# Transformer block: three-branch gated attention, gated convolution, convolutional gated feed-forward

A Trainium2 kernel in Tile, and a series of changes to it. Each change is traced through the code, then its result is given.

The kernel runs one transformer block over 512 tokens of width 1024, with most large matmuls done as three products of float32r high and low parts. `Stream` loads weight tiles on the sync queue into three `raw` slots and splits them, ScalarE for the high part and VectorE or GpSimd for the low part, into tiles, nearly all in four `ring` slots, that `W.next` hands out in the order of `items`. A startup under `tc.manual_schedule()` loads `xT`, `xt` and the bias rows and projects the values and first keys. The attention part loop then alternates scores, softmax, transposes and value products with steps of a filler generator that holds the remaining projections, the compression network and the convolution. PSUM is divided into eight one-bank slots (three `mm`, two `sc`, two `pt`, one `o`), and Tile orders all accesses from the tiles that each instruction reads and writes.

## The kernel

This version passes the check below.

~~~python
import math
from contextlib import ExitStack
from itertools import chain
import numpy as np
import concourse.bass as bass
import concourse.tile as tile
from concourse import mybir
from concourse._compat import with_exitstack
from concourse.masks import make_identity
F32 = mybir.dt.float32
F32R = mybir.dt.float32r
AF = mybir.ActivationFunctionType
ALU = mybir.AluOpType
AX = mybir.AxisListType
S = 512
D = 1024
P = 128
NT = S // P
KT = D // P
HD = 64
NH = 8
NG = 2
NB = 32
NCMP = 31
DFF = 2816
NF = DFF // P
EPS = 1e-6
BIG = 1e30
TRV, OLD, PTAP = 3, 1, ()
CB = lambda m, s, p: s
CS = lambda n, i, g, bs: i > 0 and g == 1 and bs[0] == 0
FEXP, FIN = 1.0, 0.5
NWARM, NB1, PRB = 13, 8, 3
LOADS = "T0 w T1 T2 w T3 T4 T5 w v T6 T7 w w x0 x1 x2 x3 s0 w s1"
POOL_LO = {f"c1_{c}" for c in range(0, 8, 2)} | {"v1"}
T_TILES = 20
def f32(ap):
    return ap.bitcast(F32)
class Stream:
    def __init__(self, nc, raw, ring, items, loads=3, splits=2):
        self.nc, self.raw, self.ring, self.items = nc, raw, ring, items
        self.loads, self.splits = loads, splits
        self.raws, self.tiles = [], []
        self.at = 0
        self.pool_lo = set()
        self.other = {}
    def _load(self):
        n = len(self.raws)
        src, cols, name = self.items[n][:3]
        t = self.raw.tile([P, 1024], F32, tag="raw", name=f"raw_{name}")
        self.nc.sync.dma_start(t[:, :cols], src)
        self.raws.append(t)
    def _split(self):
        n = len(self.tiles)
        _, cols, name = self.items[n][:3]
        pool, tag, bufs = self.other.get(name, (self.ring, "ring", None))
        t = pool.tile([P, 2, 1024], F32R, tag=tag, bufs=bufs, name=f"w_{name}")
        self.nc.scalar.activation(t[:, 0, :cols], self.raws[n][:, :cols], AF.Copy)
        eng = self.nc.gpsimd if name in self.pool_lo else self.nc.vector
        eng.tensor_tensor(t[:, 1, :cols], self.raws[n][:, :cols], f32(t[:, 0, :cols]),
                                     op=ALU.subtract)
        self.tiles.append(t)
    def ahead(self, splits, loads):
        last = len(self.items)
        while len(self.tiles) < min(self.at + splits, last):
            while len(self.raws) <= len(self.tiles):
                self._load()
            self._split()
        while len(self.raws) < min(self.at + loads, last):
            self._load()
    def next(self, ahead=None):
        ahead = self.splits if ahead is None else ahead
        self.ahead(1, 1)
        t = self.tiles[self.at]
        self.at += 1
        self.ahead(ahead, ahead + self.loads)
        return t
@with_exitstack
def block_kernel(ctx: ExitStack, tc: tile.TileContext, a, out):
    nc = tc.nc
    MM = nc.tensor.matmul
    act = nc.scalar.activation
    const = ctx.enter_context(tc.tile_pool(name="const", bufs=1))
    rawp = ctx.enter_context(tc.tile_pool(name="rawp", bufs=3))
    ringp = ctx.enter_context(tc.tile_pool(name="ringp", bufs=4))
    hpool = ctx.enter_context(tc.tile_pool(name="hpool", bufs=1))
    ps = ctx.enter_context(tc.tile_pool(name="ps", bufs=1, space=bass.MemoryType.PSUM))
    dram = ctx.enter_context(tc.tile_pool(name="dram", bufs=1, space=bass.MemoryType.DRAM))
    def bank(tag, bufs, name):
        return ps.tile([P, 512], F32, tag=tag, bufs=bufs, name=name)
    mm_bank = lambda name: bank("mm", 3, name)
    sc_bank = lambda name: bank("sc", 2, name)
    pt_bank = lambda name: bank("pt", 2, name)
    o_bank = lambda name: bank("o", 1, name)
    def split(hi, lo, src):
        act(hi, src, AF.Copy)
        nc.vector.tensor_tensor(lo, src, f32(hi), op=ALU.subtract)
    VK = [0, 2, 5, KT]
    items = [(a["w_v"][:, 280 * VK[n]:280 * VK[n + 1]], 280 * (VK[n + 1] - VK[n]), f"v{n}") for n in range(3)]
    wt = lambda n, name: (a["w_t"][n].rearrange("p k c -> p (k c)"), 1024, name)
    c1 = lambda c: (a["w_c1"][c].rearrange("p l c -> p (l c)"), 1024, f"c1_{c}")
    items += [wt(2, "k0"), wt(3, "k1"), wt(4, "q0"), wt(5, "q1"), wt(0, "c0"), wt(1, "c1")]
    items += [c1(0), c1(1), wt(6, "q2"), c1(2), c1(3), wt(7, "q3")] + [c1(c) for c in range(4, 8)]
    items += [wt(n, f"t{n}") for n in range(8, T_TILES)]
    OK = [4, 5, 6, 7, 0, 1, 2, 3]
    items += [(a["w_o"][k * P:(k + 1) * P, :], 1024, f"o{k}") for k in OK]
    UP = [m + h * NF for m in range(NF) for h in range(2)]
    items += [(a["w_u"][m].rearrange("p k c -> p (k c)"), 1024, f"u{m}") for m in UP]
    items += [(a["w_d"][f * P:(f + 1) * P, :], 1024, f"d{f}") for f in range(NF)]
    W = Stream(nc, rawp, ringp, items)
    W.pool_lo |= POOL_LO
    def mm3(dst, wh, wl, xh, xl, first, last):
        MM(dst, wh, xh, start=first, stop=False)
        MM(dst, wh, xl, start=False, stop=False)
        MM(dst, wl, xh, start=False, stop=last)
    opool_cm = tc.tile_pool(name="opool", bufs=2)
    opool = opool_cm.__enter__()
    ph1_cm = tc.tile_pool(name="ph1", bufs=1)
    ph1 = ph1_cm.__enter__()
    def r16(name, dt=F32):
        return ph1.tile([P, 4096], dt, tag="r16", bufs=3, name=name)
    def t2(name):
        return ph1.tile([P, 520], F32, tag="t2", bufs=3, name=name)
    startup = tc.manual_schedule()
    startup.__enter__()
    first = const.tile([P, 1], F32, name="first")
    nc.vector.memset(first, 0.0)
    act(first, first, AF.Exp)
    gT = const.tile([P, KT], F32, name="gT")
    nc.sync.dma_start(gT, a["g_mix_pre"])
    xT = r16("xT").rearrange("p (k s) -> p k s", k=KT)
    xt = r16("xt").rearrange("p (t d) -> p t d", t=NT)
    oh = t2("oh")
    relT = const.tile([NB, NH], F32, name="relT")
    nc.sync.dma_start(oh[:NB, :S], a["onehot"])
    nc.sync.dma_start(relT, a["relT"])
    zero = ph1.tile([P, S], F32R, tag="pth", bufs=2, name="zero")
    nc.vector.memset(f32(zero), 0.0)
    wu = mm_bank("wu")
    for n in range(NWARM):
        MM(wu, zero[:, :P], zero, start=n == 0, stop=n == NWARM - 1)
        if n == NB1:
            pb = mm_bank("pb")
            MM(pb[:NH, :], relT, oh[:NB, :S], start=True, stop=True)
    vec = t2("vec")
    act(vec[:NH, :S], pb[:NH, :], AF.Copy, scale=-1.0)
    vbig = ph1.tile([NH, P], F32, tag="gz", bufs=1, name="vbig")
    nc.gpsimd.memset(vbig, BIG)
    vd = dram.tile([NH, 640], F32, name="vd")
    vrows = [dram.tile([P, 4 * 640], F32, name=f"vrows{n}") for n in range(2)]
    for what in LOADS.split():
        if what == "w":
            W.ahead(0, len(W.raws) + 1)
        elif what == "v":
            nc.sync.dma_start(vd[:, :S], vec[:NH, :S])
            nc.sync.dma_start(vd[:, S:], vbig)
        elif what[0] == "s":
            n = int(what[1])
            nc.sync.dma_start(vrows[n], bass.AP(tensor=vd.tensor, offset=vd.offset + n * 4 * 640,
                                                ap=[[0, P], [1, 4 * 640]]))
        elif what[0] == "T":
            k = int(what[1])
            nc.sync.dma_start(xT[:, k, :], a["xT"][k * P:(k + 1) * P, :])
        else:
            t = int(what[1])
            nc.sync.dma_start(xt[:, t, :], a["x"][t * P:(t + 1) * P, :])
    mhalf = const.tile([P, 1], F32, name="mhalf")
    nc.gpsimd.memset(mhalf, -0.5)
    ident = const.tile([P, P], F32, name="ident")
    make_identity(nc, ident)
    zc = [ph1.tile([P, NH, 32], F32, name=f"zc{n}") for n in range(2)]
    bd = ph1.tile([P, 2, 4, P], F32R, name="bd")
    for z in zc:
        nc.gpsimd.memset(z, 0.0)
    nc.gpsimd.memset(f32(bd), 0.0)
    G = const.tile([P, NT, 24], F32, name="G")
    KC = const.tile([P, 2, NG, 32], F32R, name="KC")
    VC = const.tile([P, NG, 2, HD], F32R, name="VC")
    def rstd_of(sa, sb, name):
        r = const.tile([P, 1], F32, tag="rstd", bufs=4, name=name)
        if sb is None:
            nc.gpsimd.tensor_scalar(r, sa, 1.0, EPS, op0=ALU.mult, op1=ALU.add)
        else:
            nc.gpsimd.tensor_scalar(r, sa, sb, EPS, op0=ALU.add, op1=ALU.add)
        nc.gpsimd.tensor_tensor(r, r, mhalf, op=ALU.pow)
        return r
    def stat(name):
        return const.tile([P, 2], F32, tag="stat", bufs=8, name=name)
    hT = hpool.tile([P, 2, KT, S], F32R, name="hT", tag="hT")
    def transposes(t, q, src, name):
        tr = pt_bank(f"tr_{name}_{t}_{q}")
        for k in range(4):
            nc.tensor.transpose(tr[:, k * P:(k + 1) * P],
                                src[:, (4 * q + k) * P:(4 * q + k + 1) * P], ident)
        return tr.rearrange("p (k c) -> p k c", k=4)
    def split_turned(dst, t, q, tr):
        split(dst[:, 0, 4 * q:4 * q + 4, t * P:(t + 1) * P], dst[:, 1, 4 * q:4 * q + 4, t * P:(t + 1) * P], tr)
    def transposed(dst, t, src, name):
        for q in range(2):
            split_turned(dst, t, q, transposes(t, q, src, name))
    V2 = ph1.tile([P, NT, 2, NG, 2, HD], F32R, name="V2")
    R = const.tile([P, 2, NT], F32, name="R")
    Rb = ph1.tile([P, S], F32, name="Rb")
    ones = ph1.tile([P, P], F32, tag="ptl", bufs=2, name="ones")
    nc.gpsimd.memset(ones, 1.0)
    pvs = [o_bank("pv0"), sc_bank("pv1"), sc_bank("pv2"), pt_bank("pv3")]
    wv = []
    for k in range(KT):
        act(hT[:, 0, k, :], xT[:, k, :], AF.Copy, scale=gT[:, k:k + 1])
        nc.vector.scalar_tensor_tensor(hT[:, 1, k, :], xT[:, k, :], gT[:, k:k + 1], f32(hT[:, 0, k, :]),
                                       op0=ALU.mult, op1=ALU.subtract)
        if k == 6:
            W.ahead(1, 1)
        if k in VK:
            wv.append(W.next(0))
        w, kk = wv[-1], k - VK[len(wv) - 1]
        mv = w[:, :, kk * 280:kk * 280 + 280]
        for t in range(NT):
            pv, tok = pvs[t][:, :280], slice(t * P, (t + 1) * P)
            MM(pv, hT[:, 0, k, tok], mv[:, 0], start=k == 0, stop=False)
            MM(pv, hT[:, 1, k, tok], mv[:, 0], start=False, stop=False)
            MM(pv, hT[:, 0, k, tok], mv[:, 1], start=False, stop=k == KT - 1)
    dgs = ph1.tile([P, S], F32, tag="pth", bufs=2, name="dgs")
    def square1(t):
        ss = stat(f"ss_{t}")
        act(xt[:, t, :], xt[:, t, :], AF.Square, scale=1.0 / 32.0, accum_out=ss[:, 0:1])
        nc.gpsimd.tensor_scalar(ss[:, 0:1], ss[:, 0:1], 1.0, EPS, op0=ALU.mult, op1=ALU.add)
        nc.gpsimd.tensor_tensor(R[:, 0, t:t + 1], ss[:, 0:1], mhalf, op=ALU.pow)
        nc.vector.tensor_scalar(dgs[:, t * P:(t + 1) * P], ident, R[:, 0, t:t + 1], None, op0=ALU.mult)
    def proj_steps(p, w, k0=0, k1=KT):
        for k in range(k0, k1):
            c = slice(k * P, (k + 1) * P)
            mm3(p, w[:, 0, c], w[:, 1, c], hT[:, 0, k, :], hT[:, 1, k, :], k == 0, k == KT - 1)
            yield
    def proj(name, ahead=None):
        p = mm_bank(f"pp_{name}")
        for _ in proj_steps(p, W.next(ahead)):
            pass
        return p
    W.ahead(2, 3)
    for t in range(NT):
        square1(t)
    W.ahead(3, 3)
    pk = [proj("k0", 0), proj("k1", 0)]
    pq = pt_bank("pp_q0")
    wq = W.next(0)
    W.ahead(1, 2)
    for _ in proj_steps(pq, wq, 0, PRB):
        pass
    prb = mm_bank("prb")
    MM(prb, ones, dgs, start=True, stop=True)
    act(Rb, prb, AF.Copy)
    for _ in proj_steps(pq, wq, PRB, KT):
        pass
    nc.vector.tensor_scalar(R[:, 1], R[:, 0], -1.0, None, op0=ALU.mult)
    U = r16("U").rearrange("p (h u) -> p h u", h=NH)
    for n, v in enumerate(vrows):
        nc.sync.dma_start(U[:, 4 * n:4 * n + 4, :], bass.AP(tensor=v.tensor, offset=v.offset + P - 1,
                                                            ap=[[4 * 640 - 1, P], [640, 4], [1, S]]))
    def v_out(t):
        pv = pvs[t]
        r = R[:, 0, t:t + 1]
        src = pv[:, :256].rearrange("p (b d) -> p b d", d=HD)
        v2 = V2[:, t].rearrange("p b g s d -> p (b g) s d")
        act(v2[:, :, 0, :], src, AF.Copy, scale=r)
        nc.vector.scalar_tensor_tensor(v2[:, :, 1, :], src, r, f32(v2[:, :, 0, :]), op0=ALU.mult, op1=ALU.subtract)
        e = const.tile([P, 24], F32, tag="ge", bufs=2, name=f"ge_{t}")
        act(e, pv[:, 256:280], AF.Exp, scale=R[:, 1, t:t + 1])
        nc.vector.tensor_scalar(e, e, 1.0, None, op0=ALU.add)
        nc.vector.reciprocal(G[:, t, :], e)
    startup.__exit__(None, None, None)
    convw = const.tile([P, 4, 3], F32, name="convw")
    ffnw = const.tile([P, 2 * NF, 3], F32, name="ffnw")
    peT = const.tile([P, 2, 16], F32, name="peT")
    nc.sync.dma_start(peT, a["pe"])
    nc.sync.dma_start(convw, a["conv_w"])
    nc.sync.dma_start(ffnw, a["ffn_w"])
    rmask = const.tile([P, 1], F32, name="rmask")
    nc.gpsimd.memset(rmask, 1.0)
    nc.gpsimd.memset(rmask[:NCMP], 0.0)
    def normed(p, name):
        t = t2(name)[:, :S]
        nc.vector.tensor_tensor(t, p, Rb, op=ALU.mult)
        return t
    KK = r16("KK", F32R).rearrange("p (g s j b c) -> p g s j b c", g=NG, s=2, j=NT, b=2)
    for b in range(2):
        t = normed(pk[b], f"kt{b}")
        for g in range(NG):
            own = slice(g * HD, (g + 1) * HD)
            oth = slice((1 - g) * HD, (2 - g) * HD)
            src = t[own, :].rearrange("p (j c) -> p j c", j=NT)
            split(KK[own, g, 0, :, b, :], KK[own, g, 1, :, b, :], src)
            nc.sync.dma_start(f32(KK[oth, g, :, :, b, :]), f32(KK[own, g, :, :, b, :]))
    for t in range(NT):
        v_out(t)
    Q2 = r16("Q2", F32R).rearrange("p (h t) -> p h t", h=NH)
    def queries(qa, p):
        p = normed(p, f"qt{qa}")
        for e in range(2):
            own = slice(e * HD, (e + 1) * HD)
            oth = slice((1 - e) * HD, (2 - e) * HD)
            h = 2 * qa + e
            act(Q2[own, h, :], p[own, :], AF.Copy, scale=-0.125)
            nc.vector.scalar_tensor_tensor(Q2[oth, h, :], p[own, :], -0.125, f32(Q2[own, h, :]),
                                           op0=ALU.mult, op1=ALU.subtract)
    queries(0, pq)
    queries(1, proj("q1"))
    X = opool.tile([P, 16, 2, 2, NG, 32], F32R, tag="o16", name="X")
    nc.vector.memset(f32(X[:, :, :, :, :, NCMP:]), 0.0)
    def blocks(kv, p):
        p = normed(p, f"ct{kv}")
        for lh in range(2):
            x32 = ph1.tile([P, 8, NG, 32], F32, tag="t2", bufs=3, name=f"x32_{kv}_{lh}")
            for lp in range(2):
                for g in range(NG):
                    src = p[g * HD:(g + 1) * HD, :]
                    v = bass.AP(tensor=src.tensor, offset=src.offset + lp + 16 * lh,
                                ap=[src.ap[0], [2, 8], [16, NCMP]])
                    pev = peT[lp * HD:(lp + 1) * HD, kv, lh * 8:lh * 8 + 8]
                    nc.vector.tensor_tensor(
                        x32[lp * HD:(lp + 1) * HD, :, g, :NCMP], v,
                        pev[:, :, None].to_broadcast([HD, 8, NCMP]), op=ALU.add)
            ls = slice(lh * 8, lh * 8 + 8)
            split(X[:, ls, kv, 0, :, :NCMP], X[:, ls, kv, 1, :, :NCMP], x32[:, :, :, :NCMP])
    phs = {}
    def hidden_steps(c):
        if c == 0:
            phs[0] = mm_bank("ph")
        w = W.next()
        for l in range(2):
            l2 = 2 * c + l
            for kv in range(2):
                xs = X[:, l2, kv].rearrange("p s g n -> p (s g n)")
                for s in range(2):
                    cc = slice(l * 512 + kv * 256, l * 512 + kv * 256 + 256)
                    MM(phs[0][:, kv * 256:kv * 256 + 256], xs, w[:, s, cc],
                       start=l2 == 0 and kv == 0 and s == 0, stop=l2 == 15 and kv == 1 and s == 1)
            yield
    def second_layer():
        w2 = ph1.tile([P, 2, 2, HD], F32, tag="gz", bufs=1, name="w2")
        nc.sync.dma_start(w2, a["w_c2"])
        ph = phs[0]
        g1 = t2("g1")
        act(g1[:HD, :S], ph[HD:, :], AF.Copy)
        nc.vector.tensor_tensor(g1[:HD, :S], ph[:HD, :], g1[:HD, :S], op=ALU.add)
        act(g1[:HD, :S], g1[:HD, :S], AF.Gelu_apprx_tanh)
        pg = pt_bank("pg")
        for n in range(4):
            nc.tensor.transpose(pg[:, n * HD:(n + 1) * HD], g1[:HD, n * P:(n + 1) * P], ident[:HD, :HD])
        GT = ph1.tile([P, 2, HD], F32, tag="t2", bufs=3, name="GT")
        GV = ph1.tile([P, 2, NG, 4, 32], F32, tag="t2", bufs=3, name="GV")
        pgv = pg[:, :256].rearrange("p (v f c) -> p v f c", v=2, f=2)
        nc.vector.tensor_copy(GT, pgv[:, 0])
        for g in range(NG):
            nc.vector.tensor_copy(GV[:, :, g], pgv[:, 1, :, None, 32 * g:32 * g + 32].to_broadcast([P, 2, 4, 32]))
        pc = pt_bank("pc")
        for hf in range(2):
            MM(pc[:HD, :HD], w2[:, hf, 0, :], GT[:, hf, :], start=hf == 0, stop=hf == 1)
        split(KC[:HD, 0], KC[:HD, 1], pc[:HD, :HD].rearrange("p (g n) -> p g n", g=NG))
        nc.sync.dma_start(f32(KC[HD:]), f32(KC[:HD]))
        for g in range(NG):
            pvc = pt_bank(f"pvc{g}")
            for hf in range(2):
                MM(pvc[:, :HD], GV[:, hf, g].rearrange("p r n -> p (r n)"), w2[:, hf, 1, :],
                   start=hf == 0, stop=hf == 1)
            split(VC[:, g, 0, :], VC[:, g, 1, :], pvc[:, :HD])
    def pre_steps():
        for kv in range(2):
            p = mm_bank(f"pp_c{kv}")
            yield from proj_steps(p, W.next())
            blocks(kv, p)
        yield from hidden_steps(0)
        yield from hidden_steps(1)
        for qa in (2, 3):
            p = mm_bank(f"pp_q{qa}")
            yield from proj_steps(p, W.next())
            queries(qa, p)
            if qa == 2:
                yield from hidden_steps(2)
                yield from hidden_steps(3)
        for c in range(4, 8):
            yield from hidden_steps(c)
        second_layer()
        yield
    oTc = opool.tile([P, 2, 4, S], F32R, tag="o16", name="oTc")
    oTn = opool.tile([P, 2, 4, S], F32R, tag="o16", name="oTn")
    def conv_steps():
        for c in range(4):
            pcg = mm_bank(f"pcg{c}")
            yield from proj_steps(pcg, W.next())
            z = t2(f"cz{c}")
            nc.vector.tensor_tensor(z[:, 2:S + 2], pcg, Rb, op=ALU.mult)
            nc.gpsimd.memset(z[:, :2], 0.0)
            pxt = mm_bank(f"pxt{c}")
            yield from proj_steps(pxt, W.next())
            nc.vector.tensor_tensor(z[:, 2:S + 2], pxt, z[:, 2:S + 2], op=ALU.mult)
            nc.gpsimd.tensor_tensor(z[:, 2:S + 2], z[:, 2:S + 2], Rb, op=ALU.mult)
            t = t2(f"ct{c}")
            nc.gpsimd.tensor_scalar(t[:, :S], z[:, 2:S + 2], convw[:, c, 2:3], 1.0, op0=ALU.mult, op1=ALU.mult)
            for tap in (1, 0):
                (nc.gpsimd if tap in PTAP else nc.vector).scalar_tensor_tensor(t[:, :S], z[:, tap:S + tap], convw[:, c, tap:tap + 1], t[:, :S],
                                               op0=ALU.mult, op1=ALU.add)
            nc.gpsimd.tensor_tensor(t[:, :S], t[:, :S], Rb, op=ALU.mult)
            pbg = mm_bank(f"pbg{c}")
            yield from proj_steps(pbg, W.next())
            nc.vector.tensor_tensor(t[:, :S], pbg, t[:, :S], op=ALU.mult)
            split(oTc[:, 0, c, :], oTc[:, 1, c, :], t[:, :S])
    filler = chain(pre_steps(), conv_steps())
    def fill(n):
        for _ in range(n):
            next(filler, None)
    zs = {}
    pcs = {}
    def compressed_scores(i, h0, h1):
        if i not in pcs:
            pcs[i] = CB(mm_bank, sc_bank, pt_bank)(f"pcs{i}")
        pcv = pcs[i].rearrange("p (h s n) -> p h s n", h=NH, s=2)
        for h in range(h0, h1):
            MM(pcv[:, h], Q2[:, h, i * P:(i + 1) * P], KC[:, :, h // 4, :],
               start=True, stop=True)
    def compressed_softmax(i):
        nv = 8 * i + 7
        z = zs[i] = zc[i % 2]
        if i < 2:
            nc.gpsimd.memset(z[:, :, nv:], 0.0)
        pcv = pcs[i].rearrange("p (h s n) -> p h s n", h=NH, s=2)
        zv = z[:, :, :nv]
        u0 = 384 - P * i + 31
        uv = U[:, :, u0:u0 + 16 * (nv - 1) + 1:16]
        nc.vector.tensor_tensor(zv, pcv[:, :, 0, :nv], uv, op=ALU.add)
        nc.vector.tensor_tensor(zv, pcv[:, :, 1, :nv], zv, op=ALU.add)
        m = const.tile([P, NH], F32, tag="cm", bufs=2, name=f"cm{i}")
        nc.vector.tensor_reduce(m, zv, axis=AX.X, op=ALU.min)
        nc.vector.tensor_tensor(zv, zv, m[:, :, None].to_broadcast([P, NH, nv]), op=ALU.subtract)
        act(zv, zv, AF.Exp, scale=-1.0)
        sm = const.tile([P, NH], F32, tag="csm", bufs=2, name=f"csm{i}")
        nc.vector.tensor_reduce(sm, zv, axis=AX.X, op=ALU.add)
        nc.vector.reciprocal(sm, sm)
        gv = G[:, i, :].rearrange("p (h b) -> p h b", b=3)[:, :, 0]
        nc.vector.tensor_tensor(sm, sm, gv, op=ALU.mult)
        if i == 0:
            nc.vector.tensor_scalar(sm, sm, rmask, None, op0=ALU.mult)
        nc.vector.tensor_tensor(zv, zv, sm[:, :, None].to_broadcast([P, NH, nv]), op=ALU.mult)
    class Part:
        def __init__(self, i, g, bs):
            self.i, self.g, self.bs, self.n = i, g, bs, f"{i}{g}{bs[0]}"
            self.p, self.nk = {}, P * (i + 1)
            nb = len(bs)
            self.sums = const.tile([P, 4, nb], F32, tag=f"sums{nb}", bufs=2, name=f"sums{self.n}")
            self.mins = const.tile([P, 4, nb], F32, tag=f"mins{nb}", bufs=2, name=f"mins{self.n}")
        def score(self, r):
            i, g, nk = self.i, self.g, self.nk
            h = 4 * g + r
            q = Q2[:, h, i * P:(i + 1) * P]
            sc = sc_bank(f"sc{self.n}{r}")
            p = self.p[r] = ph1.tile([P, S], F32, tag="P", bufs=8, name=f"P{self.n}{r}")
            n = nk * len(self.bs)
            for s in range(2):
                k = KK[:, g, s, :i + 1, self.bs[0], :] if i else KK[:, g, s, 0].rearrange("p b c -> p (b c)")
                MM(sc[:, :n], q, k, start=s == 0, stop=s == 1)
            for b in range(len(self.bs)):
                v = p[:, b * nk:(b + 1) * nk]
                m = self.mins[:, r, b:b + 1]
                nc.vector.tensor_tensor_reduce(v, sc[:, b * nk:(b + 1) * nk], U[:, h, 384 - P * i:S], 1.0, 3e38,
                                               ALU.add, ALU.min, m)
                act(v, v, AF.Exp, bias=m, scale=-1.0, accum_out=self.sums[:, r, b:b + 1])
        def scale(self, r0=0, r1=4):
            i, g, nk, bs = self.i, self.g, self.nk, self.bs
            sums = self.sums[:, r0:r1]
            nc.vector.reciprocal(sums, sums)
            gv = G[:, i, 12 * g:12 * g + 12].rearrange("p (r b) -> p r b", b=3)
            nc.vector.tensor_tensor(sums, sums, gv[:, r0:r1, 1 + bs[0]:2 + bs[-1]], op=ALU.mult)
            for r in range(r0, r1):
                for b in range(len(bs)):
                    v = self.p[r][:, b * nk:(b + 1) * nk]
                    nc.gpsimd.tensor_scalar(v, v, self.sums[:, r, b:b + 1], 1.0, op0=ALU.mult, op1=ALU.mult)
        def chunks(self):
            return [(b, j) for b in range(len(self.bs)) for j in range(self.i + 1)]
        def turn(self, b, j):
            tr = pt_bank(f"tr{self.n}{b}{j}")
            c0 = b * self.nk + j * P
            for r in range(4):
                nc.tensor.transpose(tr[:, r * P:(r + 1) * P], self.p[r][:, c0:c0 + P], ident)
            pth = ph1.tile([P, S], F32R, tag="pth", bufs=2, name=f"pth{self.n}{b}{j}")
            ptl = ph1.tile([P, S], F32R, tag="ptl", bufs=2, name=f"ptl{self.n}{b}{j}")
            split(pth, ptl, tr)
            return pth, ptl
        def pv(self, o, b, j, pt, first, last):
            v = V2[:, j, self.bs[b], self.g].rearrange("p s d -> p (s d)")
            MM(o, v, pt[0], start=first, stop=False)
            MM(o, v, pt[1], start=False, stop=last)
    def compressed_turn(i, g):
        tr = pt_bank(f"trc{i}{g}")
        nc.tensor.transpose(tr[:, :P], zs[i][:, 4 * g:4 * g + 4, :].rearrange("p r n -> p (r n)"), ident)
        zt = ph1.tile([P, 2, P], F32R, tag="gz", bufs=1, name=f"zt{i}{g}")
        split(zt[:, 0, :], zt[:, 1, :], tr[:, :P])
        for r in range(4):
            rows = slice(32 * r, 32 * r + 32)
            nc.sync.dma_start(f32(bd[rows, :, r, :]), f32(zt[rows]))
    def compressed_pv(o, g):
        vc = VC[:, g].rearrange("p s d -> p (s d)")
        for s in range(2):
            MM(o, vc, bd[:, s].rearrange("p r c -> p (r c)"), start=False, stop=s == 1)
    def finish(o, i, g):
        tok = slice(i * P, (i + 1) * P)
        t = t2(f"olo{i}{g}")
        act(t[:HD, :S], o[HD:, :], AF.Copy)
        ov = o[:HD, :].rearrange("p (k e c) -> p k e c", e=2, c=P)
        tv = t[:HD, :S].rearrange("p (k e c) -> p k e c", e=2, c=P)
        f = ph1.tile([P, 2, P], F32, tag="gz", bufs=1, name=f"fin{i}{g}")
        for e in range(2):
            nc.vector.tensor_tensor(f[e * HD:(e + 1) * HD], ov[:, :, e, :], tv[:, :, e, :], op=ALU.add)
        split(oTn[:, 0, 2 * g:2 * g + 2, tok], oTn[:, 1, 2 * g:2 * g + 2, tok], f)
    parts = []
    for i in range(NT - 1, -1, -1):
        for g in range(NG):
            parts += [(i, g, (0, 1))] if i == 0 else [(i, g, (0,)), (i, g, (1,))]
    nsteps = len(parts)
    PRE1, PRE2 = 8 * 4 + 2 * 4, 8 + 1
    cur = Part(*parts[0])
    for r in range(4):
        cur.score(r)
        if r % 2:
            cur.scale(r - 1, r + 1)
    o = None
    done = 0
    for n, (i, g, bs) in enumerate(parts):
        nxt = Part(*parts[n + 1]) if n + 1 < nsteps else None
        first, last = bs[0] == 0, bs[-1] == 1
        if n < 2:
            want = (PRE1, PRE1 + PRE2)[n]
        else:
            want = PRE1 + PRE2 + int(96 * ((n - 1) / (nsteps - 2)) ** FEXP)
        inner = int((want - done) * FIN) if n != 1 else 0
        fill(want - done - inner)
        done = want
        if n == 1:
            compressed_scores(i, 0, NH)
            compressed_softmax(i)
        if first:
            o = o_bank(f"o{i}{g}")
        if OLD and last and g == 1 and i:
            compressed_scores(i - 1, 0, NH)
            compressed_softmax(i - 1)
        todo = cur.chunks()
        pend = None
        for m in range(max(4, len(todo))):
            if nxt and m < 4:
                nxt.score(m)
                if not OLD and CS(n, i, g, bs):
                    compressed_scores(i - 1, 2 * m, 2 * m + 2)
                    if m == 3:
                        compressed_softmax(i - 1)
                if m % 2:
                    nxt.scale(m - 1, m + 1)
            if m < len(todo):
                pt = cur.turn(*todo[m])
                if m == 0 and (first if n > 1 else last):
                    compressed_turn(i, g)
            else:
                pt = None
            fill(inner * (m + 1) // 4 - inner * m // 4 if m < 4 else 0)
            if pend:
                cur.pv(o, *pend[0], pend[1], first and pend[0] == todo[0], False)
            pend = (todo[m], pt) if pt else None
        if pend:
            cur.pv(o, *pend[0], pend[1], first and pend[0] == todo[0], False)
        if last:
            compressed_pv(o, g)
            finish(o, i, g)
        cur = nxt
    fill(1000)
    ph1_cm.__exit__(None, None, None)
    late = ctx.enter_context(tc.tile_pool(name="late", bufs=1, reuse_waits="tile", side="right"))
    x1 = late.tile([P, NT, D], F32, name="x1")
    h2T = hpool.tile([P, 2, KT, S], F32R, tag="hT", name="h2T")
    LAST_O, LAST = 4, 3
    def token_major(w_tiles, ys, acts, on_half, on_tile, order):
        for t in range(NT):
            for hf in range(2):
                for w, k in zip(w_tiles, order):
                    one(ys[t, hf], acts, w, k, t, hf, False, k == order[-1])
                on_half(t, hf)
            on_tile(t)
    def one(y, acts, w, k, t, hf, first, last):
        oh_, ol_ = acts(k, t)
        cs = slice(hf * 512, (hf + 1) * 512)
        MM(y, oh_, w[:, 0, cs], start=first, stop=False)
        MM(y, ol_, w[:, 0, cs], start=False, stop=False)
        MM(y, oh_, w[:, 1, cs], start=False, stop=last)
    with tc.tile_pool(name="ph2", bufs=1, reuse_waits="tile") as ph2:
        g1t = ph2.tile([P, D], F32, name="g1t")
        g2t = ph2.tile([P, D], F32, name="g2t")
        nc.sync.dma_start(g1t, a["g_mix_post"].broadcast_to([P, D]))
        nc.sync.dma_start(g2t, a["g_ffn_pre"].broadcast_to([P, D]))
        nc.sync.dma_start(x1, a["x"].rearrange("(t p) d -> p t d", p=P))
        for k in OK[-LAST_O:]:
            W.other[f"o{k}"] = (ph2, "wl", LAST_O)
        def oacts(k, t):
            o_ = oTn if k < 4 else oTc
            tok = slice(t * P, (t + 1) * P)
            return o_[:, 0, k % 4, tok], o_[:, 1, k % 4, tok]
        banks = {(0, 0): pt_bank, (0, 1): pt_bank, (1, 0): mm_bank, (1, 1): mm_bank,
                 (2, 0): mm_bank, (2, 1): o_bank, (3, 0): sc_bank, (3, 1): sc_bank}
        sweep = [(1, 0), (1, 1), (2, 0), (3, 0), (3, 1), (0, 0), (0, 1), (2, 1)]
        ys = {th: banks[th](f"y{th[0]}{th[1]}") for th in sweep}
        for n, k in enumerate(OK[:-LAST_O]):
            w = W.next()
            for th in sweep:
                one(ys[th], oacts, w, k, *th, n == 0, False)
        ssq, tts = {}, {}
        def half_done(t, hf):
            if hf == 0:
                ssq[t] = stat(f"ssy{t}")
                tts[t] = ph2.tile([P, D], F32, tag="tt", bufs=3, name=f"tt{t}")
            cs = slice(hf * 512, (hf + 1) * 512)
            junk = ph2.tile([P, S], F32, tag="junk", bufs=2, name=f"jk{t}{hf}")
            act(junk, ys[t, hf], AF.Square, scale=1.0 / 32.0, accum_out=ssq[t][:, hf:hf + 1])
            nc.vector.tensor_tensor(tts[t][:, cs], ys[t, hf], g1t[:, cs], op=ALU.mult)
            if TRV == 0 and hf == 0 and t >= 2:
                transposed(h2T, t - 2, tts[t - 2], "h2")
            if TRV == 1 and hf == 1 and t in (1, 2):
                transposed(h2T, t - 1, tts[t - 1], "h2")
            if TRV == 2 and hf == 0 and t in (2, 3):
                transposed(h2T, t - 2, tts[t - 2], "h2")
        def tile_done(t):
            r = rstd_of(ssq[t][:, 0:1], ssq[t][:, 1:2], f"rsy{t}")
            s2 = stat(f"ss2_{t}")
            for hf in range(2):
                cs = slice(hf * 512, (hf + 1) * 512)
                nc.vector.scalar_tensor_tensor(x1[:, t, cs], tts[t][:, cs], r, x1[:, t, cs],
                                               op0=ALU.mult, op1=ALU.add)
                act(tts[t][:, cs], x1[:, t, cs], AF.Square, scale=1.0 / 32.0, accum_out=s2[:, hf:hf + 1])
            if TRV == 3 and t in (1, 2):
                transposed(h2T, t - 1, tts[t - 1], "h2")
            r = rstd_of(s2[:, 0:1], s2[:, 1:2], f"rs2_{t}")
            nc.vector.scalar_tensor_tensor(tts[t], x1[:, t, :], r, g2t, op0=ALU.mult, op1=ALU.mult)
        W.ahead(LAST_O + 2, LAST_O + 3)
        wl = [W.next(2) for _ in range(LAST_O)]
        token_major(wl, ys, oacts, half_done, tile_done, OK[-LAST_O:])
        def up_mm(pu, w, cols):
            for k in range(KT):
                c = slice(k * P, (k + 1) * P)
                mm3(pu[:, cols], w[:, 0, c], w[:, 1, c], h2T[:, 0, k, cols], h2T[:, 1, k, cols],
                    k == 0, k == KT - 1)
        early = []
        W.ahead(3, 6)
        for n in range(3):
            w = W.next(3 - n)
            pu = mm_bank(f"pu{n}")
            up_mm(pu, w, slice(0, 256))
            early.append((w, pu))
            if n:
                transposed(h2T, n + 1, tts[n + 1], "h2")
        for w, pu in early:
            up_mm(pu, w, slice(256, 512))
    opool_cm.__exit__(None, None, None)
    ph3 = ctx.enter_context(tc.tile_pool(name="ph3", bufs=1, reuse_waits="tile"))
    aT = ph3.tile([P, NF, 2, S], F32R, name="aT")
    def cv(name):
        return ph3.tile([P, S], F32, tag="cv", bufs=6, name=name)
    def up_conv(m, pu):
        t = cv(f"cv{m}")
        act(t, pu, AF.Copy, scale=ffnw[:, m, 2:3])
        nc.vector.scalar_tensor_tensor(t[:, 1:], pu[:, :S - 1], ffnw[:, m, 1:2], t[:, 1:], op0=ALU.mult, op1=ALU.add)
        nc.vector.scalar_tensor_tensor(t[:, 2:], pu[:, :S - 2], ffnw[:, m, 0:1], t[:, 2:], op0=ALU.mult, op1=ALU.add)
        return t
    ts = {}
    for n, m in enumerate(UP):
        if n < len(early):
            pu = early[n][1]
        else:
            w = W.next()
            pu = mm_bank(f"pu{n}")
            up_mm(pu, w, slice(0, S))
        ts[m] = up_conv(m, pu)
        if m >= NF:
            f = m - NF
            tg, tu = ts[f], ts[m]
            act(tg, tg, AF.Gelu_apprx_tanh)
            nc.vector.tensor_tensor(tg, tg, tu, op=ALU.mult)
            split(aT[:, f, 0, :], aT[:, f, 1, :], tg)
    def dacts(f, t):
        tok = slice(t * P, (t + 1) * P)
        return aT[:, f, 0, tok], aT[:, f, 1, tok]
    banks = {(0, 0): pt_bank, (0, 1): pt_bank, (1, 0): o_bank, (1, 1): sc_bank,
             (2, 0): sc_bank, (2, 1): mm_bank, (3, 0): mm_bank, (3, 1): mm_bank}
    ys = {th: banks[th](f"z{th[0]}{th[1]}") for th in banks}
    for f in range(NF - LAST):
        w = W.next()
        for th in banks:
            one(ys[th], dacts, w, f, *th, f == 0, False)
    gpo = ph3.tile([P, D], F32, name="gpo")
    nc.sync.dma_start(gpo, a["g_ffn_post"].broadcast_to([P, D]))
    fin = {}
    def half_done(t, hf):
        if hf == 0:
            fin[t] = stat(f"ssz{t}")
        junk, tt = cv(f"jz{t}{hf}"), cv(f"tz{t}{hf}")
        act(junk, ys[t, hf], AF.Square, scale=1.0 / 32.0, accum_out=fin[t][:, hf:hf + 1])
        nc.vector.tensor_tensor(tt, ys[t, hf], gpo[:, hf * 512:(hf + 1) * 512], op=ALU.mult)
        fin[t, hf] = tt
    def tile_done(t):
        r = rstd_of(fin[t][:, 0:1], fin[t][:, 1:2], f"rsz{t}")
        for hf in range(2):
            cs = slice(hf * 512, (hf + 1) * 512)
            nc.vector.scalar_tensor_tensor(fin[t, hf], fin[t, hf], r, x1[:, t, cs], op0=ALU.mult, op1=ALU.add)
            nc.sync.dma_start(out[t * P:(t + 1) * P, cs], fin[t, hf])
    wl = [W.next(1) for _ in range(LAST)]
    token_major(wl, ys, dacts, half_done, tile_done, list(range(NF - LAST, NF)))
def _bucket_onehot():
    d = np.arange(S)
    df = np.maximum(d, 1).astype(np.float32)
    large = 16 + (np.log(df / np.float32(16)) / np.float32(math.log(8.0)) * np.float32(16)).astype(np.int32)
    bucket = np.where(d < 16, d, np.minimum(large, NB - 1))
    m = np.zeros((NB, S), np.float32)
    m[bucket, S - 1 - d] = 1.0
    return m
def _layout(i):
    w = i["w_in"][0]
    def cols(c0, n=P):
        return w[:, c0:c0 + n].reshape(KT, P, n).transpose(1, 0, 2)
    order = [512, 640, 768, 1024] + [P * q for q in range(4)]
    for c in range(4):
        order += [1816 + P * c, 2328 + P * c, 1304 + P * c]
    w_v = np.concatenate([cols(896), cols(1152, 152)], axis=2).reshape(P, KT * 280)
    c1 = np.stack([i["w_cmp_k1"][0].reshape(16, P, 256), i["w_cmp_v1"][0].reshape(16, P, 256)], axis=2)
    c2 = np.stack([i["w_cmp_k2"][0].reshape(2, P, HD), i["w_cmp_v2"][0].reshape(2, P, HD)], axis=2)
    pe = np.stack([i["pe_cmp_k"][0].reshape(16, P).T, i["pe_cmp_v"][0].reshape(16, P).T], axis=1)
    arrays = {
        "x": i["x"][0],
        "xT": i["x"][0].T,
        "g_mix_pre": i["norm_mix_pre"][0].reshape(KT, P).T, "g_mix_post": i["norm_mix_post"],
        "g_ffn_pre": i["norm_ffn_pre"], "g_ffn_post": i["norm_ffn_post"],
        "w_t": np.stack([cols(c) for c in order]),
        "w_v": w_v,
        "w_c1": c1.reshape(8, 2, P, 512).transpose(0, 2, 1, 3),
        "w_c2": c2.transpose(1, 0, 2, 3),
        "pe": pe,
        "relT": i["rel_bias"].T,
        "onehot": _bucket_onehot(),
        "conv_w": i["conv_mix_w"][0].reshape(3, 4, P).transpose(2, 1, 0),
        "ffn_w": i["ffn_conv_w"][0].reshape(3, 2 * NF, P).transpose(2, 1, 0),
        "w_o": i["w_out"][0],
        "w_u": i["w_ffn_up"][0].reshape(KT, P, 2 * NF, P).transpose(2, 1, 0, 3),
        "w_d": i["w_ffn_down"][0],
    }
    return {k: np.ascontiguousarray(v) for k, v in arrays.items()}
def kernel(**inputs):
    import concourse.bacc as bacc
    from concourse.bass_utils import run_bass_kernel_spmd
    arrays = _layout({k: np.asarray(v) for k, v in inputs.items()})
    nc = bacc.Bacc("TRN2", target_bir_lowering=False, num_devices=1)
    a = {k: nc.dram_tensor(f"in_{k}", v.shape, mybir.dt.from_np(v.dtype), kind="ExternalInput").ap()
         for k, v in arrays.items()}
    out = nc.dram_tensor("out_0", (S, D), F32, kind="ExternalOutput").ap()
    with tile.TileContext(nc) as tc:
        block_kernel(tc, a, out)
    r = run_bass_kernel_spmd(nc, [{f"in_{k}": v for k, v in arrays.items()}], core_ids=[0])
    return r.results[0]["out_0"].reshape(1, S, D)
~~~

## The check

Each version is built for the chip and then run in the instruction-level simulator with its race detector on. The run must end, and the outputs must be finite and agree with the reference within bounds. A version can fail by a data race (a PSUM bank conflict among them), a semaphore race, a deadlock, NaN or inf, wrong values, a read of memory that it has not written, or a refusal by the build. The simulator fills memory that was never written with NaN and refuses most reads of bytes that still belong to an earlier tile. Tile gives a tile its slot at its first write; tiles of one tag take their slots in the order in which the code first writes them, while other ready work may be reordered; a deadlock over slots is found when the kernel is built.

## Change 1, to the kernel above

~~~diff
--- before.py
+++ after.py
@@ -30,8 +30,8 @@
 CB = lambda m, s, p: s
 CS = lambda n, i, g, bs: i > 0 and g == 1 and bs[0] == 0
 FEXP, FIN = 1.0, 0.5
-NWARM, NB1, PRB = 13, 8, 3
-LOADS = "T0 w T1 T2 w T3 T4 T5 w v T6 T7 w w x0 x1 x2 x3 s0 w s1"
+NWARM, NB1, PRB = 13, 3, 3
+LOADS = "T0 w T1 T2 w T3 T4 T5 w T6 T7", "w w x0 x1 v x2 x3 s0", "w s1"
 POOL_LO = {f"c1_{c}" for c in range(0, 8, 2)} | {"v1"}
 T_TILES = 20
 def f32(ap):
@@ -139,16 +139,12 @@
     wu = mm_bank("wu")
     for n in range(NWARM):
         MM(wu, zero[:, :P], zero, start=n == 0, stop=n == NWARM - 1)
-        if n == NB1:
-            pb = mm_bank("pb")
-            MM(pb[:NH, :], relT, oh[:NB, :S], start=True, stop=True)
     vec = t2("vec")
-    act(vec[:NH, :S], pb[:NH, :], AF.Copy, scale=-1.0)
     vbig = ph1.tile([NH, P], F32, tag="gz", bufs=1, name="vbig")
     nc.gpsimd.memset(vbig, BIG)
     vd = dram.tile([NH, 640], F32, name="vd")
     vrows = [dram.tile([P, 4 * 640], F32, name=f"vrows{n}") for n in range(2)]
-    for what in LOADS.split():
+    def load(what):
         if what == "w":
             W.ahead(0, len(W.raws) + 1)
         elif what == "v":
@@ -164,6 +160,8 @@
         else:
             t = int(what[1])
             nc.sync.dma_start(xt[:, t, :], a["x"][t * P:(t + 1) * P, :])
+    for what in LOADS[0].split():
+        load(what)
     mhalf = const.tile([P, 1], F32, name="mhalf")
     nc.gpsimd.memset(mhalf, -0.5)
     ident = const.tile([P, P], F32, name="ident")
@@ -209,6 +207,12 @@
         act(hT[:, 0, k, :], xT[:, k, :], AF.Copy, scale=gT[:, k:k + 1])
         nc.vector.scalar_tensor_tensor(hT[:, 1, k, :], xT[:, k, :], gT[:, k:k + 1], f32(hT[:, 0, k, :]),
                                        op0=ALU.mult, op1=ALU.subtract)
+        if k == NB1:
+            pb = mm_bank("pb")
+            MM(pb[:NH, :], relT, oh[:NB, :S], start=True, stop=True)
+            act(vec[:NH, :S], pb[:NH, :], AF.Copy, scale=-1.0)
+            for what in LOADS[1].split():
+                load(what)
         if k == 6:
             W.ahead(1, 1)
         if k in VK:
@@ -221,6 +225,8 @@
             MM(pv, hT[:, 1, k, tok], mv[:, 0], start=False, stop=False)
             MM(pv, hT[:, 0, k, tok], mv[:, 1], start=False, stop=k == KT - 1)
     dgs = ph1.tile([P, S], F32, tag="pth", bufs=2, name="dgs")
+    for what in LOADS[2].split():
+        load(what)
     def square1(t):
         ss = stat(f"ss_{t}")
         act(xt[:, t, :], xt[:, t, :], AF.Square, scale=1.0 / 32.0, accum_out=ss[:, 0:1])
~~~

The change moves the `pb` matmul, the `vec` copy and part of the startup loads into the `k` loop at `k == NB1`, and the last loads behind that loop. Two things are to be checked: whether each "w" at its new place requests only raw tiles whose slots free up without waiting on loads queued behind them, and whether `vec` is written before "v" stores it and `vrows` is filled.

At `k == 0` and `k == 2`, `W.next(0)` splits `v0` and `v1` and loads `k0` and `k1`, so at `k == 3` `self.at` is 2 and `len(W.raws)` is 5. `W.ahead(0, len(W.raws) + 1)` loads up to `self.at + loads`: the first "w" goes to 8 raw tiles (`q0`, `q1`, `c0`), the second to 11, starting with `c1`. Tag `raw` has three slots. The splits of `v2`, `k0` and `k1` free three, but `c1` needs the split of `q0`, which `W.ahead(3, 3)` writes behind `square1`.

Under `tc.manual_schedule()` queues keep the written order. A DMA's wait sits on its issuing sequencer (the Trainium skill, "DMA: Bandwidth & Descriptors"), so the sync queue stops at `c1` with `x0` behind it. `square1(0)` waits for `x0`, and ScalarE, a strict FIFO (the Trainium skill, "PSUM — Partial Sum Buffer"), never reaches the split of `q0`. The circle is closed.

The copy into `vec` precedes "v", and "v" precedes "s0" and "s1". Yet "v" also stands behind `c1`, so `vbig` keeps the only `gz` slot, which `w2` needs.

Verdict: it deadlocks.

Result: the version deadlocked.

~~~text
DeadlockException: Deadlock detected!
Tile raw_c1_216 (needed by I-217, InstDMACopy from kernel.py::51) is waiting for a slot of tag 'raw' of pool 'rawp' (bufs=3); all of that tag's slots are held by raw_c0_214, raw_q0_210, raw_q1_212.
Tile w2_901 (needed by I-902, InstDMACopy from kernel.py::347) is waiting for a slot of tag 'gz' of pool 'ph1' (bufs=1); all of that tag's slots are held by vbig_108.
If the tiles on a line above must be live at the same time, raise bufs= for their tag or give some of them another tag.
  line 763, in kernel: with tile.TileContext(nc) as tc:
~~~

## Change 2, to the kernel above

~~~diff
--- before.py
+++ after.py
@@ -30,8 +30,8 @@
 CB = lambda m, s, p: s
 CS = lambda n, i, g, bs: i > 0 and g == 1 and bs[0] == 0
 FEXP, FIN = 1.0, 0.5
-NWARM, NB1, PRB = 13, 8, 3
-LOADS = "T0 w T1 T2 w T3 T4 T5 w v T6 T7 w w x0 x1 x2 x3 s0 w s1"
+NWARM, NB1, NB2, PRB = 13, 1, 3, 3
+LOADS = "T0 w T1 T2 w T3 T4 T5 w T6 T7", "x0 x1 v x2 x3 s0", "s1"
 POOL_LO = {f"c1_{c}" for c in range(0, 8, 2)} | {"v1"}
 T_TILES = 20
 def f32(ap):
@@ -99,8 +99,8 @@
     items = [(a["w_v"][:, 280 * VK[n]:280 * VK[n + 1]], 280 * (VK[n + 1] - VK[n]), f"v{n}") for n in range(3)]
     wt = lambda n, name: (a["w_t"][n].rearrange("p k c -> p (k c)"), 1024, name)
     c1 = lambda c: (a["w_c1"][c].rearrange("p l c -> p (l c)"), 1024, f"c1_{c}")
-    items += [wt(2, "k0"), wt(3, "k1"), wt(4, "q0"), wt(5, "q1"), wt(0, "c0"), wt(1, "c1")]
-    items += [c1(0), c1(1), wt(6, "q2"), c1(2), c1(3), wt(7, "q3")] + [c1(c) for c in range(4, 8)]
+    items += [wt(2, "k0"), wt(3, "k1"), wt(0, "c0"), wt(4, "q0"), wt(5, "q1"), wt(1, "c1")]
+    items += [wt(6, "q2"), c1(0), c1(1), c1(2), c1(3), wt(7, "q3")] + [c1(c) for c in range(4, 8)]
     items += [wt(n, f"t{n}") for n in range(8, T_TILES)]
     OK = [4, 5, 6, 7, 0, 1, 2, 3]
     items += [(a["w_o"][k * P:(k + 1) * P, :], 1024, f"o{k}") for k in OK]
@@ -139,16 +139,12 @@
     wu = mm_bank("wu")
     for n in range(NWARM):
         MM(wu, zero[:, :P], zero, start=n == 0, stop=n == NWARM - 1)
-        if n == NB1:
-            pb = mm_bank("pb")
-            MM(pb[:NH, :], relT, oh[:NB, :S], start=True, stop=True)
     vec = t2("vec")
-    act(vec[:NH, :S], pb[:NH, :], AF.Copy, scale=-1.0)
     vbig = ph1.tile([NH, P], F32, tag="gz", bufs=1, name="vbig")
     nc.gpsimd.memset(vbig, BIG)
     vd = dram.tile([NH, 640], F32, name="vd")
     vrows = [dram.tile([P, 4 * 640], F32, name=f"vrows{n}") for n in range(2)]
-    for what in LOADS.split():
+    def load(what):
         if what == "w":
             W.ahead(0, len(W.raws) + 1)
         elif what == "v":
@@ -164,6 +160,8 @@
         else:
             t = int(what[1])
             nc.sync.dma_start(xt[:, t, :], a["x"][t * P:(t + 1) * P, :])
+    for what in LOADS[0].split():
+        load(what)
     mhalf = const.tile([P, 1], F32, name="mhalf")
     nc.gpsimd.memset(mhalf, -0.5)
     ident = const.tile([P, P], F32, name="ident")
@@ -209,6 +207,13 @@
         act(hT[:, 0, k, :], xT[:, k, :], AF.Copy, scale=gT[:, k:k + 1])
         nc.vector.scalar_tensor_tensor(hT[:, 1, k, :], xT[:, k, :], gT[:, k:k + 1], f32(hT[:, 0, k, :]),
                                        op0=ALU.mult, op1=ALU.subtract)
+        if k == NB1:
+            pb = mm_bank("pb")
+            MM(pb[:NH, :], relT, oh[:NB, :S], start=True, stop=True)
+        if k == NB2:
+            act(vec[:NH, :S], pb[:NH, :], AF.Copy, scale=-1.0)
+            for what in LOADS[1].split():
+                load(what)
         if k == 6:
             W.ahead(1, 1)
         if k in VK:
@@ -221,6 +226,8 @@
             MM(pv, hT[:, 1, k, tok], mv[:, 0], start=False, stop=False)
             MM(pv, hT[:, 0, k, tok], mv[:, 1], start=False, stop=k == KT - 1)
     dgs = ph1.tile([P, S], F32, tag="pth", bufs=2, name="dgs")
+    for what in LOADS[2].split():
+        load(what)
     def square1(t):
         ss = stat(f"ss_{t}")
         act(xt[:, t, :], xt[:, t, :], AF.Square, scale=1.0 / 32.0, accum_out=ss[:, 0:1])
@@ -242,15 +249,15 @@
         square1(t)
     W.ahead(3, 3)
     pk = [proj("k0", 0), proj("k1", 0)]
-    pq = pt_bank("pp_q0")
+    pc0 = pt_bank("pp_c0")
     wq = W.next(0)
     W.ahead(1, 2)
-    for _ in proj_steps(pq, wq, 0, PRB):
+    for _ in proj_steps(pc0, wq, 0, PRB):
         pass
     prb = mm_bank("prb")
     MM(prb, ones, dgs, start=True, stop=True)
     act(Rb, prb, AF.Copy)
-    for _ in proj_steps(pq, wq, PRB, KT):
+    for _ in proj_steps(pc0, wq, PRB, KT):
         pass
     nc.vector.tensor_scalar(R[:, 1], R[:, 0], -1.0, None, op0=ALU.mult)
     U = r16("U").rearrange("p (h u) -> p h u", h=NH)
@@ -303,8 +310,6 @@
             act(Q2[own, h, :], p[own, :], AF.Copy, scale=-0.125)
             nc.vector.scalar_tensor_tensor(Q2[oth, h, :], p[own, :], -0.125, f32(Q2[own, h, :]),
                                            op0=ALU.mult, op1=ALU.subtract)
-    queries(0, pq)
-    queries(1, proj("q1"))
     X = opool.tile([P, 16, 2, 2, NG, 32], F32R, tag="o16", name="X")
     nc.vector.memset(f32(X[:, :, :, :, :, NCMP:]), 0.0)
     def blocks(kv, p):
@@ -322,6 +327,9 @@
                         pev[:, :, None].to_broadcast([HD, 8, NCMP]), op=ALU.add)
             ls = slice(lh * 8, lh * 8 + 8)
             split(X[:, ls, kv, 0, :, :NCMP], X[:, ls, kv, 1, :, :NCMP], x32[:, :, :, :NCMP])
+    blocks(0, pc0)
+    for qa in range(2):
+        queries(qa, proj(f"q{qa}"))
     phs = {}
     def hidden_steps(c):
         if c == 0:
@@ -365,19 +373,16 @@
                    start=hf == 0, stop=hf == 1)
             split(VC[:, g, 0, :], VC[:, g, 1, :], pvc[:, :HD])
     def pre_steps():
-        for kv in range(2):
-            p = mm_bank(f"pp_c{kv}")
-            yield from proj_steps(p, W.next())
-            blocks(kv, p)
-        yield from hidden_steps(0)
-        yield from hidden_steps(1)
+        p = mm_bank("pp_c1")
+        yield from proj_steps(p, W.next())
+        blocks(1, p)
         for qa in (2, 3):
             p = mm_bank(f"pp_q{qa}")
             yield from proj_steps(p, W.next())
             queries(qa, p)
             if qa == 2:
-                yield from hidden_steps(2)
-                yield from hidden_steps(3)
+                for c in range(4):
+                    yield from hidden_steps(c)
         for c in range(4, 8):
             yield from hidden_steps(c)
         second_layer()
@@ -516,7 +521,7 @@
         for g in range(NG):
             parts += [(i, g, (0, 1))] if i == 0 else [(i, g, (0,)), (i, g, (1,))]
     nsteps = len(parts)
-    PRE1, PRE2 = 8 * 4 + 2 * 4, 8 + 1
+    PRE1, PRE2 = 8 * 3 + 2 * 4, 8 + 1
     cur = Part(*parts[0])
     for r in range(4):
         cur.score(r)
~~~

The change moves the `c0` projection into the startup, `q0` behind it, reorders the weight items, and moves the bias and `x` loads to `k == NB2` and behind the `k` loop. Two things are to be checked: whether the order of `items` equals the order in which `W.next` is called, and whether the fills of `PRE1` and `PRE2` steps complete `queries(3)` and `second_layer` before their results are read.

`items` now reads `v0` to `v2`, `k0`, `k1`, `c0`, `q0`, `q1`, `c1`, `q2`, `c1_0` to `c1_3`, `q3`, `c1_4` to `c1_7`, then the `t` tiles. The calls of `W.next` come as three in the `k` loop, two in `pk`, one for `wq` (used for `pc0`), two in `for qa in range(2)`, and then the filler: `pp_c1`, `pp_q2`, `hidden_steps` 0 to 3, `pp_q3`, `hidden_steps` 4 to 7, and the convolution. Each call meets its own weight. The second and third lists of `LOADS` hold no "w", so no moved load queues behind a raw tile whose split waits for it, and the copy into `vec` at `k == NB2` stands before "v".

`PRE1` is 32: 8 steps each for `c1`, `q2` and `q3`, plus 4 times 2 for the first hidden tiles. The 32nd step ends at the last `yield` of `q3`, so `queries(3, p)` runs on step 33. At `n == 1` `inner` is 0 and `fill(9)` runs first: steps 33 to 40 cover `queries(3, p)` and `hidden_steps` 4 to 7, and step 41 runs `second_layer`.

`compressed_scores(i, 0, NH)` follows that fill, as does `nxt.score(m)` for the first part with `g` equal to 1. Heads 6 and 7 of `Q2`, and `KC`, are written before they are read.

Verdict: it passes the check.

Result: the version passed the check.

## Change 3, on top of change 2

~~~diff
--- before.py
+++ after.py
@@ -30,6 +30,8 @@
 CB = lambda m, s, p: s
 CS = lambda n, i, g, bs: i > 0 and g == 1 and bs[0] == 0
 FEXP, FIN = 1.0, 0.5
+CONV = " ".join(f"g{c} x{c} b{c}" for c in range(4))
+ORDER = "c1 q2:4 h0 q2:4 h1 q3:4 h2 q3:4 h3 g0:4 h4 g0:4 h5 x0:4 h6 x0:4 h7 s b0 " + CONV[9:]
 NWARM, NB1, NB2, PRB = 13, 1, 3, 3
 LOADS = "T0 w T1 T2 w T3 T4 T5 w T6 T7", "x0 x1 v x2 x3 s0", "s1"
 POOL_LO = {f"c1_{c}" for c in range(0, 8, 2)} | {"v1"}
@@ -100,8 +102,24 @@
     wt = lambda n, name: (a["w_t"][n].rearrange("p k c -> p (k c)"), 1024, name)
     c1 = lambda c: (a["w_c1"][c].rearrange("p l c -> p (l c)"), 1024, f"c1_{c}")
     items += [wt(2, "k0"), wt(3, "k1"), wt(0, "c0"), wt(4, "q0"), wt(5, "q1"), wt(1, "c1")]
-    items += [wt(6, "q2"), c1(0), c1(1), c1(2), c1(3), wt(7, "q3")] + [c1(c) for c in range(4, 8)]
-    items += [wt(n, f"t{n}") for n in range(8, T_TILES)]
+    named = {"q2": wt(6, "q2"), "q3": wt(7, "q3")}
+    named.update({f"h{c}": c1(c) for c in range(8)})
+    named.update({f"{n}{c}": wt(8 + 3 * c + k, f"t{n}{c}") for c in range(4) for k, n in enumerate("gxb")})
+    steps = {"s": 1, "q2": 8, "q3": 8, "c1": 8}
+    steps.update({f"h{c}": 2 for c in range(8)})
+    steps.update({f"{n}{c}": 8 for c in range(4) for n in "gxb"})
+    order = []
+    for what in ORDER.split():
+        name, _, count = what.partition(":")
+        order.append((name, int(count) if count else steps[name]))
+    assert {n for n, _ in order} == set(steps) and all(sum(c for n, c in order if n == k) == v for k, v in steps.items())
+    done_by = lambda names: max(sum(c for _, c in order[:n + 1]) for n, (k, _) in enumerate(order) if k in names)
+    PRE1, PRE2, TOTAL = done_by(["q2", "q3", "c1"]), done_by(["s"]), sum(steps.values())
+    seen = {"c1"}
+    for name, _ in order:
+        if name not in seen and name in named:
+            items.append(named[name])
+            seen.add(name)
     OK = [4, 5, 6, 7, 0, 1, 2, 3]
     items += [(a["w_o"][k * P:(k + 1) * P, :], 1024, f"o{k}") for k in OK]
     UP = [m + h * NF for m in range(NF) for h in range(2)]
@@ -372,45 +390,58 @@
                 MM(pvc[:, :HD], GV[:, hf, g].rearrange("p r n -> p (r n)"), w2[:, hf, 1, :],
                    start=hf == 0, stop=hf == 1)
             split(VC[:, g, 0, :], VC[:, g, 1, :], pvc[:, :HD])
-    def pre_steps():
+    def c1_steps():
         p = mm_bank("pp_c1")
         yield from proj_steps(p, W.next())
         blocks(1, p)
-        for qa in (2, 3):
-            p = mm_bank(f"pp_q{qa}")
-            yield from proj_steps(p, W.next())
-            queries(qa, p)
-            if qa == 2:
-                for c in range(4):
-                    yield from hidden_steps(c)
-        for c in range(4, 8):
-            yield from hidden_steps(c)
+    def q_steps(qa):
+        p = mm_bank(f"pp_q{qa}")
+        yield from proj_steps(p, W.next())
+        queries(qa, p)
+    def s_steps():
         second_layer()
         yield
     oTc = opool.tile([P, 2, 4, S], F32R, tag="o16", name="oTc")
     oTn = opool.tile([P, 2, 4, S], F32R, tag="o16", name="oTn")
-    def conv_steps():
-        for c in range(4):
-            pcg = mm_bank(f"pcg{c}")
-            yield from proj_steps(pcg, W.next())
-            z = t2(f"cz{c}")
-            nc.vector.tensor_tensor(z[:, 2:S + 2], pcg, Rb, op=ALU.mult)
-            nc.gpsimd.memset(z[:, :2], 0.0)
-            pxt = mm_bank(f"pxt{c}")
-            yield from proj_steps(pxt, W.next())
-            nc.vector.tensor_tensor(z[:, 2:S + 2], pxt, z[:, 2:S + 2], op=ALU.mult)
-            nc.gpsimd.tensor_tensor(z[:, 2:S + 2], z[:, 2:S + 2], Rb, op=ALU.mult)
-            t = t2(f"ct{c}")
-            nc.gpsimd.tensor_scalar(t[:, :S], z[:, 2:S + 2], convw[:, c, 2:3], 1.0, op0=ALU.mult, op1=ALU.mult)
-            for tap in (1, 0):
-                (nc.gpsimd if tap in PTAP else nc.vector).scalar_tensor_tensor(t[:, :S], z[:, tap:S + tap], convw[:, c, tap:tap + 1], t[:, :S],
-                                               op0=ALU.mult, op1=ALU.add)
-            nc.gpsimd.tensor_tensor(t[:, :S], t[:, :S], Rb, op=ALU.mult)
-            pbg = mm_bank(f"pbg{c}")
-            yield from proj_steps(pbg, W.next())
-            nc.vector.tensor_tensor(t[:, :S], pbg, t[:, :S], op=ALU.mult)
-            split(oTc[:, 0, c, :], oTc[:, 1, c, :], t[:, :S])
-    filler = chain(pre_steps(), conv_steps())
+    cz, ct = {}, {}
+    def g_steps(c):
+        p = mm_bank(f"pcg{c}")
+        yield from proj_steps(p, W.next())
+        z = cz[c] = t2(f"cz{c}")
+        nc.vector.tensor_tensor(z[:, 2:S + 2], p, Rb, op=ALU.mult)
+        nc.gpsimd.memset(z[:, :2], 0.0)
+    def x_steps(c):
+        p = mm_bank(f"pxt{c}")
+        yield from proj_steps(p, W.next())
+        z = cz[c]
+        nc.vector.tensor_tensor(z[:, 2:S + 2], p, z[:, 2:S + 2], op=ALU.mult)
+        nc.gpsimd.tensor_tensor(z[:, 2:S + 2], z[:, 2:S + 2], Rb, op=ALU.mult)
+        t = ct[c] = t2(f"ct{c}")[:, :S]
+        nc.gpsimd.tensor_scalar(t, z[:, 2:S + 2], convw[:, c, 2:3], 1.0, op0=ALU.mult, op1=ALU.mult)
+        for tap in (1, 0):
+            nc.vector.scalar_tensor_tensor(t, z[:, tap:S + tap], convw[:, c, tap:tap + 1], t,
+                                           op0=ALU.mult, op1=ALU.add)
+        nc.gpsimd.tensor_tensor(t, t, Rb, op=ALU.mult)
+    def b_steps(c):
+        p = mm_bank(f"pbg{c}")
+        yield from proj_steps(p, W.next())
+        nc.vector.tensor_tensor(ct[c], p, ct[c], op=ALU.mult)
+        split(oTc[:, 0, c, :], oTc[:, 1, c, :], ct[c])
+    kinds = {"q": q_steps, "h": hidden_steps, "g": g_steps, "x": x_steps, "b": b_steps}
+    def work():
+        live = {}
+        for name, count in order:
+            if name not in live:
+                live[name] = (c1_steps() if name == "c1" else s_steps() if name == "s"
+                              else kinds[name[0]](int(name[1:])))
+            left[name] = left.get(name, steps[name]) - count
+            for _ in range(count):
+                next(live[name])
+                yield
+            if not left[name]:
+                next(live[name], None)
+    left = {}
+    filler = work()
     def fill(n):
         for _ in range(n):
             next(filler, None)
@@ -521,7 +552,7 @@
         for g in range(NG):
             parts += [(i, g, (0, 1))] if i == 0 else [(i, g, (0,)), (i, g, (1,))]
     nsteps = len(parts)
-    PRE1, PRE2 = 8 * 3 + 2 * 4, 8 + 1
+    PRE1, PRE2 = 8 * 4 + 2 * 4, 8 + 1
     cur = Part(*parts[0])
     for r in range(4):
         cur.score(r)
~~~

The change replaces the two filler generators by one that interleaves named steps as `ORDER` lists them, and derives the weight order from the same list. Two things are to be checked: whether the ring, `t2` and `mm` slots suffice for the tiles that interleaved steps hold open, and whether the `PRE1` and `PRE2` that the part loop uses bring `second_layer` before `compressed_scores` reads `KC`.

`W.next` splits two tiles ahead. While `q2` is open with `h0` and `h1` split, the call for `h0` brings `q3`, which makes four ring tiles; `h2` is split by the call for `h1`, after the last use of `q2`. The pairs around `q3`, `g0` and `x0` follow the same count. Of the three `mm` slots, `ph` and one projection are open together. `ct0` stays open across `second_layer` beside `g1` and `GT`, and `GV` takes the slot of `g1` after its transposes. Three `t2` slots suffice.

`ORDER` counts 8 steps for `c1`, 32 after `h3`, 42 after `g0`, 48 after the first half of `x0`, 50 after `h6`, 54 after `x0`, 56 after `h7` and 57 after `s`. The derived `PRE2` is therefore 57. Before the part loop, however, `PRE1, PRE2 = 8 * 4 + 2 * 4, 8 + 1` sets them to 40 and 9.

At `n == 1` `want` is 49, the first step of `h6`. `second_layer` is step 57, so `compressed_scores(i, 0, NH)`, issued right after this fill, reads `KC` before any instruction has written it.

Verdict: it reads memory that it has not written, or goes out of bounds.

Result: the version read memory that it had not written, or went out of bounds.

~~~text
RuntimeError: Attempt to read data for sbuf tensor KC_141 (id: 24) accessed memory that's uninitialized
~~~

## Change 4, to the kernel above

~~~diff
--- before.py
+++ after.py
@@ -30,8 +30,8 @@
 CB = lambda m, s, p: s
 CS = lambda n, i, g, bs: i > 0 and g == 1 and bs[0] == 0
 FEXP, FIN = 1.0, 0.5
-NWARM, NB1, PRB = 13, 8, 3
-LOADS = "T0 w T1 T2 w T3 T4 T5 w v T6 T7 w w x0 x1 x2 x3 s0 w s1"
+NWARM, NB1, PRB = 13, 3, 3
+LOADS = "T0 w T1 T2 w T3 T4 T5 w T6 T7", "x0 x1 v x2 x3 s0", "s1"
 POOL_LO = {f"c1_{c}" for c in range(0, 8, 2)} | {"v1"}
 T_TILES = 20
 def f32(ap):
@@ -148,7 +148,7 @@
     nc.gpsimd.memset(vbig, BIG)
     vd = dram.tile([NH, 640], F32, name="vd")
     vrows = [dram.tile([P, 4 * 640], F32, name=f"vrows{n}") for n in range(2)]
-    for what in LOADS.split():
+    def load(what):
         if what == "w":
             W.ahead(0, len(W.raws) + 1)
         elif what == "v":
@@ -164,6 +164,8 @@
         else:
             t = int(what[1])
             nc.sync.dma_start(xt[:, t, :], a["x"][t * P:(t + 1) * P, :])
+    for what in LOADS[0].split():
+        load(what)
     mhalf = const.tile([P, 1], F32, name="mhalf")
     nc.gpsimd.memset(mhalf, -0.5)
     ident = const.tile([P, P], F32, name="ident")
@@ -209,6 +211,12 @@
         act(hT[:, 0, k, :], xT[:, k, :], AF.Copy, scale=gT[:, k:k + 1])
         nc.vector.scalar_tensor_tensor(hT[:, 1, k, :], xT[:, k, :], gT[:, k:k + 1], f32(hT[:, 0, k, :]),
                                        op0=ALU.mult, op1=ALU.subtract)
+        if k == NB1:
+            pb = mm_bank("pb")
+            MM(pb[:NH, :], relT, oh[:NB, :S], start=True, stop=True)
+            act(vec[:NH, :S], pb[:NH, :], AF.Copy, scale=-1.0)
+            for what in LOADS[1].split():
+                load(what)
         if k == 6:
             W.ahead(1, 1)
         if k in VK:
@@ -221,6 +229,8 @@
             MM(pv, hT[:, 1, k, tok], mv[:, 0], start=False, stop=False)
             MM(pv, hT[:, 0, k, tok], mv[:, 1], start=False, stop=k == KT - 1)
     dgs = ph1.tile([P, S], F32, tag="pth", bufs=2, name="dgs")
+    for what in LOADS[2].split():
+        load(what)
     def square1(t):
         ss = stat(f"ss_{t}")
         act(xt[:, t, :], xt[:, t, :], AF.Square, scale=1.0 / 32.0, accum_out=ss[:, 0:1])
~~~

The change splits `LOADS` into three lists issued at three places, drops its last three "w" entries, and adds a `pb` matmul and `vec` copy at `k == NB1` beside the earlier ones. Two things are to be checked: whether both `pb` tiles get `mm` slots and `vec` is correct when "v" stores it, and whether `W.ahead` loads the remaining raw tiles without a circular wait.

`NB1` is 3, so the warm-up loop writes one `pb` at `n == 3` and the `k` loop writes another at `k == 3`. With `wu` they take the three `mm` slots. `k0`, `k1` and `prb` then take these slots again: the 13 matmuls of `wu` are over, and each `pb` is read by a `vec` copy written earlier. The first `pb` falls inside the accumulation of `wu`, but its start flag clears bits only in its own 2 KiB bank (the Trainium skill, "PSUM — Partial Sum Buffer"). Both copies write all of `vec[:NH, :S]` from the same `relT` and `oh`, and "v" follows the second.

The first group loads `v0` to `v2`. `W.next(0)` then loads `k0`, `k1` and `q0` at `k` equal to 0, 2 and 5, each right behind the split that frees its slot. "x0" to "s0" stand between `k1` and `q0`, and "s1" behind `q0`, all ahead of `square1`. Every wait on the sync queue thus points to work whose inputs were loaded earlier in that queue, so no circle forms.

Verdict: it passes the check.

Result: the version passed the check.

## Change 5, on top of change 4

~~~diff
--- before.py
+++ after.py
@@ -139,11 +139,7 @@
     wu = mm_bank("wu")
     for n in range(NWARM):
         MM(wu, zero[:, :P], zero, start=n == 0, stop=n == NWARM - 1)
-        if n == NB1:
-            pb = mm_bank("pb")
-            MM(pb[:NH, :], relT, oh[:NB, :S], start=True, stop=True)
     vec = t2("vec")
-    act(vec[:NH, :S], pb[:NH, :], AF.Copy, scale=-1.0)
     vbig = ph1.tile([NH, P], F32, tag="gz", bufs=1, name="vbig")
     nc.gpsimd.memset(vbig, BIG)
     vd = dram.tile([NH, 640], F32, name="vd")
~~~

The change removes the `pb` matmul from the warm-up loop and the `vec` copy after it, leaving the pair at `k == NB1`. Two things are to be checked: whether the remaining copy writes every part of `vec` that "v" stores, before that store, and whether `pb` and `vec`, now first written inside the `k` loop, get their `mm` and `t2` slots without a circular wait.

The remaining copy is `act(vec[:NH, :S], pb[:NH, :], AF.Copy, scale=-1.0)` at `k == 3`, and `NB1` lies within the eight trips of the loop. It covers 8 rows of 512 columns, exactly what "v" stores from `vec`; the other 128 columns of `vd` come from `vbig`, filled by `nc.gpsimd.memset(vbig, BIG)` ahead of the loop. `LOADS[1]`, with "v" and "s0", is issued after the copy in the same branch, and "s1" after the loop. Tile sees the write before the read and orders the store behind it.

In tag `mm`, `wu` is first, `pb` second and `k0` third. `k1` and `prb` can take the slots of `wu`, which only the warm-up matmuls touch, and of `pb`, whose one reader is the copy at `k == 3`.

In tag `t2` the order is `oh`, `vec`, `kt0`; `kt1` can take the slot of `oh` after the `pb` matmul, and `qt0` that of `vec` after its store. The `pb` matmul reads `relT` and `oh`, loaded at the very start, and stands behind the matmuls of trips 0 to 2, whose weights and `xT` rows are all in the first list. All releases precede their claims.

Verdict: it passes the check.

Result: the version passed the check.
